# Transformer stack: latent attention, MLPs, conformer, forget-gate attention and SwiGLU

A Trainium2 kernel in Tile, and a series of changes to it. Each change is traced through the code, then its result is given.

The kernel runs the layers for 512 tokens with activations held feature-major, 128 features per partition block and tokens along the free dimension. `Weights` streams weight loads by DMA and splits each block into a high and a low F32R part, so `mm3` forms each product as three matmuls that accumulate in PSUM; up to nine `W` blocks are resident. Activations live in 32 `P` slots, scratch in 9 `S` slots and matmul results in 8 PSUM banks, each recycled when its last reader is done. `boundary` ends a sublayer: in two column halves, `LA` and `LB`, it finishes the output tiles, normalises them, adds them to the residual `x`, prepares the next input `h` and starts the next layer's matmuls. Tracked data dependencies order the engines, and explicit edges keep activation-table loads in place.

## The inputs

The reference program's inputs, by name, type and shape:

~~~text
x: float32 [1, 512, 1024]
positions: int32 [1, 512]
sandwich_gains: float32 [2, 4, 1024]
even_w_in: float32 [1, 1024, 2208]
even_sc_kernel: float32 [1, 3, 512]
even_q_norm: float32 [1, 384]
even_w_uq: float32 [1, 384, 768]
even_kv_norm: float32 [1, 256]
even_w_ukv: float32 [1, 256, 1024]
even_w_out: float32 [1, 1024, 1024]
odd_w_pw1: float32 [1, 1024, 2048]
odd_b_pw1: float32 [1, 2048]
odd_w_dw: float32 [1, 31, 1024]
odd_b_dw: float32 [1, 1024]
odd_ln_g: float32 [1, 1024]
odd_ln_b: float32 [1, 1024]
odd_w_pw2: float32 [1, 1024, 1024]
odd_b_pw2: float32 [1, 1024]
mlp_w1: float32 [2, 1024, 4096]
mlp_w2: float32 [2, 4096, 1024]
meta_tokens_2: float32 [16, 1024]
norm1_w_2: float32 [1, 1024]
w_in_2: float32 [1, 1024, 2056]
b_fgate_2: float32 [1, 8]
q_norm_w_2: float32 [1, 64]
k_norm_w_2: float32 [1, 64]
w_pool_2: float32 [1, 4, 128, 128]
pool_scale_2: float32 [1, 512]
w_out_2: float32 [1, 1024, 1024]
norm2_w_2: float32 [1, 1024]
w_gate_2: float32 [1, 1024, 2816]
w_up_2: float32 [1, 1024, 2816]
w_down_2: float32 [1, 2816, 1024]
~~~

## The kernel

This version passes the check below. Parts that the changes do not touch are left out, as marked.

~~~python
import math
import numpy as np
import concourse.bacc as bacc
import concourse.bass as bass
import concourse.tile as tile
from concourse import mybir
from concourse.act_sets import SETS
from concourse.bass_utils import run_bass_kernel_spmd
F32 = mybir.dt.float32
F32R = mybir.dt.float32r
BF16 = mybir.dt.bfloat16
I32 = mybir.dt.int32
AF = mybir.ActivationFunctionType
OP = mybir.AluOpType
AX = mybir.AxisListType
PSUM = bass.MemoryType.PSUM
DRAM = bass.MemoryType.DRAM
T = 512
D = 1024
KD = D // 128
META = 16
EPS = 1e-6
FF2 = 2816
NF2 = FF2 // 128
CHUNKS = [range(0, 8), range(8, 15), range(15, 22)]
NEG = -1e30
MAGIC = 12582912.0
C1, C2, C3 = 6.28125, 0.0019353071693331003, 1.0253131677018246e-11
CONV = "VVVVEEEE"
MIX = 10
TICK2 = (4, 1)
EVEN_ODD = [c for c in range(8) if CONV[c] == "E"]
LN_ORDER = (0, 1, 2, 3, 4, 5, 6, 7)
# ... lines 34 to 41 left out
u1 u1 up0 q2 q2 um1 ue0 u1 S nc1 ut1 q2 k2 S up1 m1 k2 m1 S S R1 q3 q2 Y S km2 Y S Y ue1 k2 q3 q3 k2 Y um2 S nb2 q3
u2 u2 S mv2 u2 Y u2 nc2 S m2 ut2 Y up2 S m2 Y k3 S S Y R2 k3 k3 Y km3 k3 ue2 S Y Y v1 nb3 v1 mv3 S nc3 Y S v1 v1 v1
e1 u3 S m3 S u3 e1 Y u3 Y m3 Y um3 Y R3 S p0 Y u3 ut3 S Y S up3 ue3 S Y S Y S S Y p1 p2 p3 Y Y Y
"""
WO2_K = (4, 5, 6, 7, 0, 1, 2, 3)
NP, NS, NW = 32, 9, 9
WARM = 11
TICK = (6, 3)
AK = 7
HK = 2
LA = slice(0, 256)
TABLES = [s.name for s in SETS]
EXP_LN, LN = "natural_log_exp_and_others", "natural_log"
RSQRT, TRIG = "abs_reciprocal_sqrt_and_small", "trig_and_small"
SIGMOID, SILU = "sigmoid_and_others", "silu_and_others"
LB = slice(256, 512)
def vec_layout():
    cols, n = {}, 0
    for name, width in (("g", 64), ("sc", 12), ("qn", 3), ("kvn", 2), ("bp1", 16), ("dw", 248),
                        ("bdw", 8), ("lng", 8), ("lnb", 8), ("bp2", 8), ("n1", 8), ("n2", 8),
                        ("qn2", 1), ("kn2", 1), ("ps", 4), ("ifr", 1), ("sgn", 1), ("bd2", 2 * len(EVEN_ODD))):
        cols[name] = n
        n += width
    return cols, n
def make_plan():
    p = []
    def kin(name, c, ks):
        p.extend((name, k, c, 128) for k in ks)
    def kouter(tiles, ks=range(8)):
        p.extend((name, k, t, 128) for k in ks for name, t in tiles)
# ... lines 72 to 92 left out
    for c in range(2, 8):
        kin("pw1", c, range(8))
        kin("pw1", 8 + c, range(8))
    for i in range(2 * len(EVEN_ODD)):
        kin("taps", i, range(16))
    kouter([("pw2", t) for t in range(4)])
# ... lines 99 to 125 left out
def steps(order):
    for s in order.split():
        name, _, n = s.partition("*")
        for _ in range(int(n or 1)):
            yield name
def pieces(order, use):
    use = {name: list(u) for name, u in use.items()}
    return sum([use[name].pop(0) for name in steps(order) if use.get(name)], [])
# ... lines 134 to 151 left out
def host_arrays(a):
# ... lines 153 to 158 left out
    w2 = f("w_in_2")[0]
    flat = lambda m: m.reshape(m.shape[0], -1)
    dw, bdw = f("odd_w_dw")[0], f("odd_b_dw")[0]
    halves = [slice(128 * c + 64 * g, 128 * c + 64 * g + 64) for c in EVEN_ODD for g in range(2)]
# ... lines 163 to 188 left out
    vec = np.concatenate([
# ... lines 190 to 194 left out
        np.tile(f("q_norm_w_2")[0], 2)[:, None], np.tile(f("k_norm_w_2")[0], 2)[:, None],
        col(f("pool_scale_2")[0]),
        np.tile(ifr, 8)[:, None],
        np.tile(np.repeat(np.array([-1.0, 1.0], np.float32), 16), 4)[:, None],
    ] + [np.tile(bdw[r], 2)[:, None] for r in halves], 1)
# ... lines 200 to 206 left out
    }
def size(cols):
    return cols.stop - cols.start
class Weights:
    AHEAD = 4
    RAW = 3
    def __init__(self, prog, blob, raw_pool, w_pool):
        self.prog, self.nc, self.blob, self.raw_pool, self.w_pool = prog, prog.nc, blob, raw_pool, w_pool
        self.loads, self.blocks, self.loc, off = [], [], {}, 0
        for load in pack(make_plan()):
            start = 0
            for blk in load:
                c = 0
                for name, k, t, w in blk:
                    self.loc[name, k, t] = (len(self.blocks), c, w)
                    c += w
                self.blocks.append((len(self.loads), start, c))
                start += c
            self.loads.append((off, start))
            off += 128 * start
        self.raw, self.w, self.ndma, self.nsplit, self.cur = {}, {}, 0, 0, -1
        self.on_pool = range(self.loc["pw1", 7, 9][0] + 1, self.loc["pw2", 0, 0][0])
    def dma(self):
        off, cols = self.loads[self.ndma]
        r = self.raw_pool.tile([128, 1024], F32, name="raw")
        self.nc.sync.dma_start(out=r[:, :cols], in_=bass.AP(
            tensor=self.blob.tensor, offset=self.blob.offset + off, ap=[[cols, 128], [1, cols]]))
        self.raw[self.ndma] = r
        self.ndma += 1
    def advance(self, b):
        nc = self.nc
        while self.nsplit <= min(b + self.AHEAD, len(self.blocks) - 1):
            load, start, cols = self.blocks[self.nsplit]
            while self.ndma <= min(load + self.RAW - 1, len(self.loads) - 1):
                self.dma()
            w = self.w_pool.tile([128, 2, T], F32R, name="W")
            r = self.raw[load][:, start:start + cols]
            nc.scalar.activation(out=w[:, 0, :cols], in_=r, func=AF.Copy)
            eng = nc.gpsimd if self.nsplit in self.on_pool else nc.vector
            eng.tensor_sub(out=w[:, 1, :cols], in0=r, in1=w[:, 0, :cols].bitcast(F32))
            self.w[self.nsplit] = w
            self.nsplit += 1
    def more(self, limit):
        if self.nsplit < min(self.cur + 1 + limit, len(self.blocks)):
            self.advance(self.nsplit - self.AHEAD)
    def __call__(self, name, k, t):
        b, c, n = self.loc[name, k, t]
        if b > self.cur:
            self.cur = b
            self.advance(b)
        w = self.w[b]
        return w[:, 0, c:c + n], w[:, 1, c:c + n]
class Program:
# ... lines 260 to 268 left out
    def P(self):
        return self.ppool.tile([128, 2, T], F32R, name="P")
    def S(self):
        return self.spool.tile([128, 544], F32, name="S")
    def PS(self):
        return self.psum.tile([128, T], F32, name="ps")
    def pairs(self, n=4):
        tiles = [self.ppool.tile([128, 2, T], F32, name="P") for _ in range(n)]
        return [tiles[i // 2][:, i % 2] for i in range(2 * n)]
    def wide(self, dtype):
        return self.ppool.tile([128, 2, T], dtype, name="P").rearrange("p a b -> p (a b)")
    def v(self, name, i=0):
        c = self.V[name] + i
        return self.vec[:, c:c + 1]
    def move(self, eng, out, src):
        eng.dma_start(out=out.bitcast(F32), in_=src.bitcast(F32))
    def tick(self, n, n2):
        for qs, num in ((self.bg, n), (self.bg2, n2)):
            for i in range(num):
                while qs and not qs[0]:
                    qs.pop(0)
                if not qs:
                    break
                q = qs[1] if i % 2 and len(qs) > 1 and qs[1] else qs[0]
                q.pop(0)()
    def drain(self):
        while any(self.bg) or any(self.bg2):
            self.tick(2, 1)
    def mm3(self, ps, w, x, first, last):
        mm = self.nc.tensor.matmul
        mm(ps, w[0], x[0], start=first, stop=False)
        mm(ps, w[0], x[1], start=False, stop=False)
        mm(ps, w[1], x[0], start=False, stop=last)
    def units(self, name, t, xs, ks=None):
        ks = list(range(len(xs))) if ks is None else list(ks)
        def unit(i, k):
            def f(ps, cols=slice(0, T)):
                self.mm3(ps, self.W(name, k, t), (xs[i][:, 0, cols], xs[i][:, 1, cols]), i == 0, i == len(ks) - 1)
            return f
        return [unit(i, k) for i, k in enumerate(ks)]
    def gemm(self, ps, name, t, xs, ks=None):
        for f in self.units(name, t, xs, ks):
            f(ps)
    def kouter(self, names, h, ps=None, cols=slice(0, T), hooks=None, extra=None, ks=None):
        if ps is None:
            ps = [self.PS() for _ in names]
        ks = range(len(h)) if ks is None else ks
        for j, k in enumerate(ks):
            for i, (n, t) in enumerate(names):
                w = self.W(n, k, t)
                self.mm3(ps[i][:, cols], w, (h[j][:, 0, cols], h[j][:, 1, cols]), j == 0, j == len(ks) - 1)
                if extra:
                    extra(i, k, w)
            if hooks and j in hooks:
                hooks[j]()
        return ps
    def split(self, p, src, scale=None, cols=T, rows=slice(0, 128)):
        nc = self.nc
        cols = cols if isinstance(cols, slice) else slice(0, cols)
        hi, lo = p[rows, 0, cols], p[rows, 1, cols]
        if scale is None:
            nc.scalar.activation(out=hi, in_=src, func=AF.Copy)
            nc.vector.tensor_sub(out=lo, in0=src, in1=hi.bitcast(F32))
        else:
            self.head = nc.scalar.activation(out=hi, in_=src, func=AF.Copy, scale=scale).ins
            nc.vector.scalar_tensor_tensor(out=lo, in0=src, scalar=scale, in1=hi.bitcast(F32),
                                           op0=OP.mult, op1=OP.subtract)
        return p
    def rsqrts(self, jobs, dst=None):
        nc = self.nc
        qs = [self.S()[:out.shape[0], :out.shape[1]] for _, _, out in jobs]
        if self.norm_set == RSQRT:
            for s, n, out in jobs:
                self.fn(RSQRT, out=out, in_=s, func=AF.Abs_reciprocal_sqrt, scale=1.0 / n,
                        bias=self.eps[:out.shape[0]])
        else:
            for (s, n, out), q in zip(jobs, qs):
                self.fn(EXP_LN, out=q, in_=s, func=AF.Ln, scale=1.0 / n, bias=self.eps[:out.shape[0]])
            for (s, n, out), q in zip(jobs, qs):
                self.fn(EXP_LN, out=out, in_=q, func=AF.Exp, scale=-0.5)
        stt = nc.vector.scalar_tensor_tensor
        for (s, n, out), q in zip(jobs, qs):
            stt(out=q, in0=s, scalar=n * EPS, in1=out, op0=OP.add, op1=OP.mult)
        for (s, n, out), q in zip(jobs, qs):
            stt(out=q, in0=q, scalar=-0.5 / n, in1=out, op0=OP.mult, op1=OP.mult)
        for (s, n, out), q in zip(jobs, qs):
            stt(out=out if dst is None else dst, in0=q, scalar=1.5, in1=out, op0=OP.add, op1=OP.mult)
    def rsqrt(self, s, n, out, dst=None):
        self.rsqrts([(s, n, out)], dst)
        return out
    def after(self, later, earlier):
        self.tc.add_manual_dep(later, earlier.name, mybir.DependencyInfo(
            mybir.DependencyClass.NoSync, mybir.DependencyReason.DATA), reason="table set")
    def tables(self, name):
        if name == self.table_set:
            return
        self.table_set, before, self.table_fns, self.table_load = name, self.table_fns, [], None
        if name in TABLES:
            self.table_load = self.nc.scalar.add_instruction(mybir.InstLoadActFuncSet(
                name=self.nc.get_next_instruction_name(), engine=mybir.EngineType.Activation,
                act_func_set_id=TABLES.index(name), ins=[], outs=[])).ins
            for f in before:
                self.after(self.table_load, f)
    def fn(self, name, **args):
        self.tables(name)
        ins = self.nc.scalar.activation(**args).ins
        if self.table_load is not None:
            self.after(ins, self.table_load)
        self.table_fns.append(ins)
    def colsum(self, acc, cols=T):
        p = self.split(self.P(), acc, cols=cols)
        ps = self.PS()
        self.nc.tensor.matmul(ps[:, :cols], self.ones, p[:, 0, :cols], start=True, stop=False)
        self.nc.tensor.matmul(ps[:, :cols], self.ones, p[:, 1, :cols], start=False, stop=True)
        return ps
    def square_into(self, acc, src, first, eng=None):
        nc = self.nc
        if first:
            nc.scalar.activation(out=acc, in_=src, func=AF.Square)
        else:
            t = self.S()[:, :src.shape[-1]]
            nc.scalar.activation(out=t, in_=src, func=AF.Square)
            (eng or nc.vector).tensor_add(out=acc, in0=acc, in1=t)
    def rstd_acc(self, acc, n):
        ps = self.colsum(acc)
        return self.rsqrt(ps, n, self.S()[:, :T])
    def consts(self):
        nc, cp = self.nc, self.cpool
        g0 = cp.tile([128, 48], F32, name="pad0")
        nc.vector.memset(g0[:, 0:1], 0.0)
        self.vec = cp.tile([128, self.nv], F32, name="vec")
        nc.sync.dma_start(out=self.vec, in_=self.ap["vec"])
        self.eps = cp.tile([128, 1], F32, name="eps")
        nc.vector.memset(self.eps, EPS)
        self.halfpi = cp.tile([128, 1], F32, name="halfpi")
        nc.vector.memset(self.halfpi, math.pi / 2)
        self.ones = cp.tile([128, 128], F32R, name="ones")
        nc.vector.memset(self.ones.bitcast(F32), 1.0)
        self.onesf = cp.tile([128, 128], F32, name="onesf")
        nc.vector.memset(self.onesf, 1.0)
    def late_consts(self):
        nc, cp = self.nc, self.cpool
        g = nc.gpsimd
        self.ident = cp.tile([128, 128], F32, name="ident")
# ... lines 413 to 415 left out
        self.bd = cp.tile([128, 128], F32R, name="bd")
# ... lines 417 to 419 left out
        self.identb = cp.tile([128, 128], BF16, name="identb")
# ... lines 421 to 423 left out
        self.negq = cp.tile([128, 128], BF16, name="negq")
# ... lines 425 to 427 left out
        self.negk = cp.tile([128, 128], BF16, name="negk")
# ... lines 429 to 433 left out
        self.negt = cp.tile([128, 32], BF16, name="negt")
# ... lines 435 to 437 left out
        self.fold = cp.tile([128, 32], F32R, name="fold")
        g.tensor_add(out=self.fold, in0=self.ident[:, :32], in1=self.ident[:, 32:64])
        self.bfg = cp.tile([8, 1], F32, name="bfg")
        g.dma_start(out=self.bfg, in_=self.ap["bfg"].rearrange("(p o) -> p o", o=1))
    def load_x(self, eng):
        x = self.pairs()
        for k in range(8):
            eng.dma_start(out=x[k], in_=self.ap["xT"][128 * k:128 * k + 128, :])
        return x
    def angles(self):
        nc = self.nc
        V = nc.vector
        pi = self.spool.tile([128, 544], I32, name="S")[:, :T]
# ... lines 451 to 469 left out
    def pair_split(self, even, odd, src):
        nc = self.nc
        for p, r in ((even, slice(0, 64)), (odd, slice(64, 128))):
            nc.scalar.activation(out=p[r, 0], in_=src[r], func=AF.Copy)
        for p, r in ((even, slice(0, 64)), (odd, slice(64, 128))):
            nc.vector.tensor_sub(out=p[r, 1], in0=src[r], in1=p[r, 0].bitcast(F32))
# ... lines 476 to 547 left out
    def normalise(self, e, o):
        nc = self.nc
        V, A = nc.vector, nc.scalar
# ... lines 551 to 562 left out
        def score(n, j):
            if j == 0:
                jobs.append(job(n))
            jobs[n][0][j]()
        def value(n, j):
            jobs[n][1][j]()
            if n % 2 and j == nslots - 1:
                ys.append(self.normalise(jobs[n - 1][2]["ps"], jobs[n][2]["ps"]))
        slots = [(n, j) for n in range(8) for j in range(nslots)]
        return ([lambda t=t: score(*t) for t in slots], [lambda t=t: value(*t) for t in slots])
    def play(self, order, ops):
        for name in steps(order):
            ops[name].pop(0)()
        assert not any(ops.values())
    def parts(self, name, t, xs, done, ks=None, step=2):
        us = self.units(name, t, xs, ks)
        box = []
        def part(a):
            def f():
                if a == 0:
                    box.append(self.PS())
                for u in us[a:a + step]:
                    u(box[0])
                if a + step >= len(us):
                    done(box[0])
            return f
        return [part(a) for a in range(0, len(us), step)]
    def mla(self, first):
        nc = self.nc
        V, A, G, mm = nc.vector, nc.scalar, nc.gpsimd, nc.tensor.matmul
        W = self.W
# ... lines 594 to 619 left out
        self.neg_rows = [self.cpool.tile([8, 128], F32R, name=f"negr{i}") for i in range(2)]
# ... lines 621 to 634 left out
        ya = []
        def latent_norm(acc, tiles, n, name):
            r = self.rstd_acc(acc, n)
            for i, t in enumerate(tiles):
                V.scalar_tensor_tensor(out=lat[t], in0=lat[t], scalar=self.v(name, i), in1=r,
                                       op0=OP.mult, op1=OP.mult)
                qk_p[t] = self.split(self.P(), lat[t])
# ... lines 642 to 655 left out
            def last(zb):
                V.tensor_mul(out=z["t"], in0=zb, in1=z["t"])
                ya.append(self.split(self.P(), z["t"]))
# ... lines 659 to 661 left out
        def key_rope():
            V.tensor_mul(out=zr[64:128], in0=zr[64:128], in1=cs[64:128])
            A.activation(out=cs[64:96], in_=zr[96:128], func=AF.Copy)
            V.tensor_add(out=zr[64:96], in0=zr[64:96], in1=cs[64:96])
            box["kr"] = self.split(self.P(), zr[64:96], rows=slice(64, 96))
# ... lines 667 to 678 left out
        ROW = (96, 0)
# ... lines 680 to 696 left out
        def two(g):
            return slice(2 * (g % 2), 2 * (g % 2) + 2)
        def query(g):
            ps = self.PS()
            self.gemm(ps, "qn", g, qk_p[:3])
            self.pair_split(*qs[two(g)], ps)
        def key(g):
            ps = self.PS()
            self.gemm(ps, "kn", g, qk_p[3:])
            self.pair_split(*ks[two(g)], ps)
        def rope(g):
            for i, r0 in enumerate((64, 32)):
                hd, q = 2 * g + i, qs[two(g)][i]
                G.memset(q[ROW[i]:ROW[i] + 1, 0].bitcast(F32), 0.0)
                for c in range(2):
                    self.move(G if c else nc.sync, q[r0 + 16 * c:r0 + 16 * c + 16], rp[c][16 * hd:16 * hd + 16])
        def v_block(g, b):
            if b % 2 == 0:
                vps[g, b // 2] = self.PS()
            ps = vps[g, b // 2][:, 256 * (b % 2):256 * (b % 2) + 256]
            for k in range(2):
                xk = qk_p[3 + k][:, :, 128 * b:128 * b + 128]
                self.mm3(ps, (xk[:, 0], xk[:, 1]), W("v", k, g), k == 0, k == 1)
        def v_evac(g, b):
            o = vt[b][1]
            src = vps[g, b // 2][:, 256 * (b % 2):256 * (b % 2) + 256].rearrange("p (h d) -> p h d", d=64)
            A.activation(out=o[0][:, :, 0, :], in_=src, func=AF.Copy)
            V.tensor_sub(out=o[1][:, :, 0, :], in0=src, in1=o[0][:, :, 0, :].bitcast(F32))
        mxs = {}
        def maxima(g, i):
            if i == 0:
                mxs[g] = self.S()
            mx, s = mxs[g], 2 * (g % 2) + i
            for b in range(4):
                ps = self.PS()
                mm(ps, qs[s][:, 0, 128 * b:128 * b + 128], ks[s][:, 0], start=True, stop=True)
                V.tensor_reduce(out=mx[:, 4 * i + b:4 * i + b + 1], in_=ps, op=OP.max, axis=AX.X)
        def rows(g):
            self.max_rows(mxs[g], qs[2 * (g % 2):2 * (g % 2) + 2], ROW)
        def job(n):
            s, c = n % 4, 128 * (n % 4) - 64 * (n % 2)
            def slot(j):
                cs = slice(128 * j, 128 * j + 128)
                kh, kl = ks[s][:, 0, cs], ks[s][:, 1, cs]
                return [(((kh, 0), (kh, 1), (kl, 0)), 0, None,
                         lambda: (vt[j][0][:, 0, c:c + 128], vt[j][0][:, 1, c:c + 128]))]
            return self.head_jobs(qs[s], [slot(j) for j in range(4)], scale, ("AV", "VP", "AV", "VP"))
        m = []
        def out_tile(o):
            if o % 2 == 0:
                m.extend(self.pairs(1))
            ps = self.PS()
            self.gemm(ps, "wo", o, ya, range(4))
            A.activation(out=m[o], in_=ps, func=AF.Copy)
        S, Y = self.head_ops(job, yb, 4)
# ... lines 752 to 764 left out
        x = self.load_x(nc.gpsimd)
        acc = self.S()[:, :T]
        ps5 = self.kouter([("wo", o) for o in range(5)], yb, ks=range(4, 8))
        for o in range(5):
            V.tensor_add(out=m[o], in0=ps5[o], in1=m[o])
            self.square_into(acc, m[o], o == 0)
        y = ya + yb
        def evac(ps, o, cols):
            A.activation(out=m[o][:, cols], in_=ps, func=AF.Copy)
        last = [(o, self.units("wo", o, y), evac) for o in range(5, 8)]
        return self.boundary(x, m, acc, last, 1, ("g", 16), first)
    def boundary(self, x, m, acc, last, gi, nxt, first, extra=None):
        nc = self.nc
        V, A, G, mm = nc.vector, nc.scalar, nc.gpsimd, nc.tensor.matmul
        self.norm_set = RSQRT
        self.tables(RSQRT)
        r, tm, acc2 = self.PS(), self.PS(), self.S()[:, :T]
        h = []
        sq = {}
        def evac(i, ps, cols):
            o, _, f = last[i]
            f(ps[:, cols], o, cols)
            if i < 2:
                self.square_into(acc[:, cols], m[o][:, cols], False)
            else:
                sq[0] = self.S()[:, :256]
                A.activation(out=sq[0], in_=m[o][:, cols], func=AF.Square)
        def tile(i, cols, part=slice(0, None), ps=None):
            ps = ps or self.PS()
            for f in last[i][1][part]:
                f(ps[:, cols], cols)
            return ps
        def sums(cols):
            ps = self.PS()[:, :sq[0].shape[-1]]
            mm(ps, self.onesf, acc[:, cols], start=True, stop=False)
            mm(ps, self.onesf, sq[0], start=False, stop=True)
            return ps
        def update(k, cols):
            if cols is LA:
                h.append(self.P())
            t = tm[:, cols]
            V.scalar_tensor_tensor(out=t, in0=m[k][:, cols], scalar=self.v("g", 8 * gi + k),
                                   in1=r[:, cols], op0=OP.mult, op1=OP.mult)
            V.tensor_add(out=x[k][:, cols], in0=t, in1=x[k][:, cols])
        def update2(k, cols):
            self.split(h[k], x[k][:, cols], self.v(nxt[0], nxt[1] + k), cols=cols)
            self.W.more(8)
        def updates(ks, cols):
            ks = list(ks)
            update(ks[0], cols)
            for a, b in zip(ks, ks[1:] + [None]):
                if b is not None:
                    update(b, cols)
                update2(a, cols)
        for i in range(3):
            ps = tile(i, LA)
            evac(i, ps, LA)
        pb = [tile(0, LB, slice(0, 5))]
        s = sums(LA)
        tile(0, LB, slice(5, None), pb[0])
        self.rsqrt(s, D, self.S()[:, :size(LA)], r[:, LA])
        updates(range(4), LA)
        for i in (1, 2):
            pb.append(tile(i, LB))
        for i in range(3):
            evac(i, pb[i], LB)
        box = {}
        def hook():
            box["s"] = sums(LB)
            updates(range(4, 8), LA)
            self.rsqrt(box["s"], D, self.S()[:, :size(LB)], r[:, LB])
            updates(range(8), LB)
            for k in range(8):
                self.square_into(acc2[:, LA], x[k][:, LA], k == 0)
            for k in range(8):
                self.square_into(acc2[:, LB], x[k][:, LB], k == 0)
        ps = self.kouter(first, h, None, LA, {HK: hook}, extra and extra[0], range(8))
        self.kouter(first, h, ps, LB, None, extra and extra[1])
        return x, h, ps, lambda: self.rstd_acc(acc2, D)
    def mlp(self, d, x, h, ps4, rs, gi, nxt, first, extra=None, mid=None):
        nc = self.nc
        V, A = nc.vector, nc.scalar
        m = None
        macc = None
        for c in range(4):
            if c == 1 and mid:
                mid()
            hid = []
            def evac(*zs):
                ts = [self.S()[:, :T] for _ in zs]
                for z, t in zip(zs, ts):
                    V.scalar_tensor_tensor(out=t, in0=z, scalar=0.0, in1=rs, op0=OP.max, op1=OP.mult)
                for t in ts:
                    A.activation(out=t, in_=t, func=AF.Square)
                    hid.append(self.split(self.P(), t))
            for f in range(4 if c == 0 else 8 * c, 8 * c + 8):
                z = self.PS()
# ... lines 862 to 868 left out
            for o in range(5 if c == 3 else 8):
# ... lines 870 to 875 left out
                if c == 3:
                    if o == 0:
                        macc = self.S()[:, :T]
                    self.square_into(macc, m[o], o == 0)
        def evac(ps, o, cols):
            V.tensor_add(out=m[o][:, cols], in0=ps, in1=m[o][:, cols])
        last = [(o, self.units(f"w2{d}", o, hid, range(24, 32)), evac) for o in range(5, 8)]
        return self.boundary(x, m, macc, last, gi, nxt, first, extra)
    def conformer(self, x, h, ps4, rs, first):
        nc = self.nc
        V, A, G, mm, W = nc.vector, nc.scalar, nc.gpsimd, nc.tensor.matmul, self.W
        vv = self.pairs()
        late, mixed = [], []
        def conv_dve(c, up, dst, taps, bias):
            box = {}
            def tap(t):
                w, u = self.v("dw", 31 * c + t), up[:, t:t + T]
                if t == taps[0]:
                    acc = box["acc"] = self.PS()
                    if bias:
                        V.tensor_scalar(out=acc, in0=u, scalar1=w, scalar2=self.v("bdw", c), op0=OP.mult, op1=OP.add)
                    else:
                        V.tensor_scalar(out=acc, in0=u, scalar1=w, scalar2=None, op0=OP.mult)
                else:
                    acc = box["acc"]
                    V.scalar_tensor_tensor(out=dst if dst is not None and t == taps[-1] else acc, in0=u, scalar=w,
                                           in1=acc, op0=OP.mult, op1=OP.add)
            return [lambda t=t: tap(t) for t in taps], box
        def conv_pool(c, up, dst, taps):
            def tap(t):
                w, u = self.v("dw", 31 * c + t), up[:, t:t + T]
                if t == taps[0]:
                    A.activation(out=dst, in_=u, func=AF.Identity, scale=w, bias=self.v("bdw", c))
                    return
                p = self.S()[:, :T]
                A.activation(out=p, in_=u, func=AF.Copy, scale=w)
                G.tensor_add(out=dst, in0=dst, in1=p)
            return [lambda t=t: tap(t) for t in taps]
        def conv_pe(c, u):
            n = self.split(self.P(), u).rearrange("p l (t f) -> p f l t", f=2)
            x = [self.wide(F32R)[:, :544].rearrange("p (l t) -> p l t", l=2) for _ in range(2)]
            for i in range(2):
# ... lines 918 to 920 left out
                for o, f, t in ((slice(0, 64), 1, 8), (slice(64, 128), 0, 7)):
                    A.activation(out=x[i][o, :, t:t + 256], in_=n[r, f], func=AF.Copy)
            late.append((c, x))
        def run_pe():
            for i, (c, x) in enumerate(late):
                sums = self.PS().rearrange("p (h t) -> p h t", h=2)
                for g in range(2):
                    for s in range(16):
                        self.mm3(sums[:, g], W("taps", s, 2 * i + g), (x[g][:, 0, s:s + 256], x[g][:, 1, s:s + 256]),
                                 s == 0, s == 15)
                        if s % 8 == 7:
                            self.tick(*TICK2)
                out = vv[c].rearrange("p (t f) -> p f t", f=2)
                for g in range(2):
                    for b in range(2):
                        r = slice(64 * b, 64 * b + 64)
                        A.activation(out=out[64 * g:64 * g + 64, b], in_=sums[r, g], func=AF.Identity,
                                     bias=self.v("bd2", 2 * i + g)[r])
        def glu(c, za, zg):
            a, g = self.S()[:, :T], self.S()[:, :T]
            V.tensor_mul(out=g, in0=zg, in1=rs)
            V.tensor_mul(out=a, in0=za, in1=rs)
            self.fn(SIGMOID, out=g, in_=g, func=AF.Sigmoid, bias=self.v("bp1", 8 + c))
            if CONV[c] == "E":
                V.scalar_tensor_tensor(out=a, in0=a, scalar=self.v("bp1", c), in1=g, op0=OP.add, op1=OP.mult)
                return conv_pe(c, a)
            up = self.wide(F32)
            G.memset(up[:, 0:15], 0.0)
            G.memset(up[:, 527:542], 0.0)
            V.scalar_tensor_tensor(out=up[:, 15:527], in0=a, scalar=self.v("bp1", c), in1=g,
                                   op0=OP.add, op1=OP.mult)
            if CONV[c] == "P":
                self.bg2.append(conv_pool(c, up, vv[c], range(31)))
            elif CONV[c] == "V":
                self.bg.append(conv_dve(c, up, vv[c], range(31), True)[0])
            else:
                self.bg2.append(conv_pool(c, up, vv[c], range(MIX)))
                taps, part = conv_dve(c, up, None, range(MIX, 31), False)
                self.bg.append(taps)
                mixed.append((c, part))
# ... lines 961 to 972 left out
            self.gemm(zg, "pw1", 8 + c, h)
            glu(c, za, zg)
            self.tick(*TICK)
        run_pe()
        self.drain()
        for c, part in mixed:
            V.tensor_add(out=vv[c], in0=part["acc"], in1=vv[c])
        self.tables(RSQRT)
        order = LN_ORDER
        mean = [self.PS()[:, :256] for _ in range(2)]
        def means(i):
            for c in order:
                mm(mean[i], self.onesf, vv[c][:, (LA, LB)[i]], start=c == order[0], stop=c == order[-1])
        means(0)
        h2 = [self.P() for _ in range(8)]
        sq = [self.PS()[:, :256] for _ in range(2)]
        mus = {}
        def squares(i, cs):
            cols = (LA, LB)[i]
            if i not in mus:
                mus[i] = self.S()[:, :256]
                A.activation(out=mus[i], in_=mean[i], func=AF.Copy, scale=1.0 / D)
            for c in cs:
                V.tensor_sub(out=vv[c][:, cols], in0=vv[c][:, cols], in1=mus[i])
                t = self.S()[:, :256]
                A.activation(out=t, in_=vv[c][:, cols], func=AF.Square)
                mm(sq[i], self.onesf, t, start=c == 0, stop=c == 7)
        def normal(i):
            cols = (LA, LB)[i]
            r = self.S()[:, :256]
            self.rsqrt(sq[i], D, r)
            self.tables(SILU)
            for c in range(8):
                y = vv[c][:, cols]
                V.tensor_mul(out=y, in0=y, in1=r)
                self.fn(SILU, out=y, in_=y, func=AF.Silu, scale=self.v("lng", c), bias=self.v("lnb", c))
                self.split(h2[c], y, cols=cols)
        squares(0, range(8))
        means(1)
        normal(0)
        for _ in range(4):
            self.W.more(8)
        hooks = {j: lambda j=j: squares(1, (2 * j, 2 * j + 1)) for j in range(3)}
        hooks[3] = lambda: (squares(1, (6, 7)), normal(1))
        m = self.pairs()
        macc = self.S()[:, :T]
        def evac(z, o, cols=slice(0, T)):
            A.activation(out=m[o][:, cols], in_=z, func=AF.Identity, bias=self.v("bp2", o))
        ps4 = self.kouter([("pw2", t) for t in range(4)], h2, None, LA, hooks)
        self.kouter([("pw2", t) for t in range(4)], h2, ps4, LB)
        for o in range(5):
            if o < 4:
# ... lines 1025 to 1028 left out
            evac(z, o)
            self.square_into(macc, m[o], o == 0)
        last = [(o, self.units("pw2", o, h2), evac) for o in range(5, 8)]
        return self.boundary(x, m, macc, last, 5, ("g", 48), first)
    def meta_norm(self):
        nc = self.nc
        V, A = nc.vector, nc.scalar
        cp = self.cpool
        mt = self.S()[:, :128].rearrange("p (k t) -> p k t", t=META)
        nc.gpsimd.dma_start(out=mt, in_=self.ap["metaT"].rearrange("(k p) t -> p k t", p=128))
        sq = self.S()[:, :128]
        A.activation(out=sq, in_=mt.rearrange("p k t -> p (k t)"), func=AF.Square)
        for w in (64, 32, 16):
            V.tensor_add(out=sq[:, :w], in0=sq[:, :w], in1=sq[:, w:2 * w])
        ps = self.colsum(sq[:, :META], cols=META)
        r = self.rsqrt(ps[:, :META], D, self.S()[:, :META])
        self.hm = cp.tile([128, 8, 64], F32R, name="hm")
        nc.gpsimd.memset(self.hm.bitcast(F32), 0.0)
        for k in range(8):
            V.scalar_tensor_tensor(out=mt[:, k], in0=mt[:, k], scalar=self.v("n1", k), in1=r,
                                   op0=OP.mult, op1=OP.mult)
        A.activation(out=self.hm[:, :, :META], in_=mt, func=AF.Copy)
        V.tensor_sub(out=self.hm[:, :, 32:32 + META], in0=mt, in1=self.hm[:, :, :META].bitcast(F32))
        self.mn = [cp.tile([128, 2, 128], F32R, name=f"mn{i}") for i in range(3)]
        for p in self.mn:
            nc.gpsimd.memset(p.bitcast(F32), 0.0)
    def meta_unit(self, ps, w, k):
        mm = self.nc.tensor.matmul
        if k:
            mm(ps[:32], self.hm[:, k, :32], w[1], start=False, stop=False)
        mm(ps, self.hm[:, k], w[0], start=k == 0, stop=k == 7)
        if not k:
            mm(ps[:32], self.hm[:, k, :32], w[1], start=False, stop=False)
    def forget_first(self):
        box = []
        def unit(i, k, w):
            if i % 2:
                if not box:
                    box.extend([self.PS()[:64] for _ in range(2)])
                self.meta_unit(box[i // 2][:, :128], w, k)
        return box, (None, unit)
    def forget(self, x, h, ps4, rs, pm2):
        nc = self.nc
# ... lines 1072 to 1074 left out
        keep = self.dram.tile([D, T], F32, name="keep")
        for k in range(8):
            nc.sync.dma_start(out=keep[128 * k:128 * k + 128, :], in_=x[k])
        rcol = cp.tile([128, 4], F32, name="rcol")
        ctail = cp.tile([40, 2, 32], F32R, name="ctail")
        po, yb, pooled = [], [], {}
        half, km = {}, {}
        ROW = (64, 0)
        quad = lambda a: a.rearrange("p (a c) -> p a c", c=128)
        def fresh(q, k, i):
            r, z = ROW[i], slice(64, 128) if i == 0 else slice(0, 64)
            for p, one in ((q, -1.0), (k, 1.0)):
                G.memset(p[z, 0].bitcast(F32), 0.0)
                G.memset(p[r:r + 5, 0].bitcast(F32), one)
        qs, ks = [], []
        def two_heads():
            for i in range(2):
                qs.append(self.P())
                ks.append(self.P())
                fresh(qs[-1], ks[-1], i)
        kt = cp.tile([128, 4, 2, 32], F32R, name="kt")
# ... lines 1096 to 1106 left out
        def tails():
            G.memset(kt.bitcast(F32), 0.0)
            for hd in range(4):
                r = ROW[hd % 2]
                G.memset(kt[r:r + 5, hd, 0].bitcast(F32), 1.0)
# ... lines 1112 to 1132 left out
        def forget_rows(c):
# ... lines 1134 to 1145 left out
            return cq, ck
        def moves(g, eng):
            for i, r in enumerate(ROW):
                hd, s = 2 * g + i, 2 * (g % 2) + i
# ... lines 1150 to 1177 left out
        def meta_turn(p):
            ps = self.PS()[:, :32]
            mm(ps, p[:, 0], self.fold, start=True, stop=False)
            mm(ps, p[:, 1], self.fold, start=False, stop=True)
            return ps
        def meta_part(name, k0, t):
            pm = self.PS()[:64, :128]
            for k in range(8):
                self.meta_unit(pm, W(name, k, t), k)
            return pm
# ... lines 1188 to 1244 left out
        def rows(g):
            mx, s = mxs[g], 2 * (g % 2)
            V.tensor_max(out=mx[:, :8], in0=mx[:, :8], in1=mx[:, 8:16])
            self.max_rows(mx, qs[s:s + 2], ROW)
# ... lines 1249 to 1256 left out
        def v_meta(g):
            ps = vps[g, 2] = self.PS()[:64, :256]
            for k in range(8):
                self.meta_unit(ps, W("vv", k, g), k)
        def v_evac(g, *blocks):
            heads = lambda a: a.rearrange("p (h d) -> p h d", d=64)
            todo = []
# ... lines 1264 to 1286 left out
            def v(j):
                return lambda: (vt[j][0][:, 0, c:c + 128], vt[j][0][:, 1, c:c + 128])
            def part(j):
                if j == 4:
                    return [(kt[:, s, pl], pl) for pl in range(2)], 480, self.negt, v(4)
                cs = slice(128 * j, 128 * j + 128)
                return ([(k[:, pl, cs], pl) for pl in range(2)], max(128 * j - 32, 0),
                        self.negk[:, 32 if j == 0 else 0:], v(j))
# ... lines 1295 to 1297 left out
        def u_meta(c):
            pm = meta_part("uu", 0, c)
            self.split(self.mn[2], pm, cols=128, rows=slice(0, 64))
        def u_turn(c):
            ps = meta_turn(self.mn[2])
            u = us[c] = self.S()
            A.activation(out=u[:, :META], in_=ps[:, :META], func=AF.Copy)
# ... lines 1305 to 1318 left out
        def u_end(c):
            u, src = us.pop(c)
            V.scalar_tensor_tensor(out=u[:, META:META + T], in0=src[:, META:META + T], scalar=1.0 / (2, 4, 8, 16)[c],
                                   in1=u[:, META:META + T], op0=OP.mult, op1=OP.subtract)
            pooled[c] = self.split(self.P(), u[:, META:META + T])
        zu = {}
        def u_parts(c):
            def done(ps):
                zu[c] = ps
            return self.parts("uu", c, h, done)
        def pool_out(c):
            ps = self.PS()
            self.gemm(ps, "pool", 0, [pooled[c]], [c])
            po.append(self.split(self.P(), ps, self.v("ps", c)))
        def qk(g, i):
            return self.parts("w2in", 4 * i + g, h, lambda z: norm1(g, z))
        def k_meta(g):
            meta_key(g, meta_part("w2in", 0, 4 + g))
        def gate_log():
            box["c"] = forget_log(pf, pg)
        def gate_sum():
            box["c"] = forget_sum(*box["c"])
        def gate_rows():
            box["c"] = forget_rows(box["c"])
        def token_scales():
            pr = self.PS()
            for b in range(4):
                mm(pr[:, b:b + 1], rs[:, 128 * b:128 * b + 128], self.ident[:, 0:1], start=True, stop=True)
            V.tensor_copy(out=rcol, in_=pr[:, :4])
# ... lines 1348 to 1350 left out
        S, Y = self.head_ops(job, yb, 3)
# ... lines 1352 to 1376 left out
        def evac(ps, o):
            V.tensor_add(out=x[o], in0=ps, in1=x[o])
            hh.append(self.split(self.P(), x[o], self.v("n2", o)))
            self.square_into(acc, x[o], o == 0, G)
# ... lines 1381 to 1388 left out
    def swiglu(self, x, h, rs):
        nc = self.nc
        V, A = nc.vector, nc.scalar
        for i, ch in enumerate(CHUNKS):
            hid = []
            def evac(zg, zu):
                a, b = self.S()[:, :T], self.S()[:, :T]
                V.tensor_mul(out=a, in0=zg, in1=rs)
                self.fn(SILU, out=a, in_=a, func=AF.Silu)
                V.tensor_mul(out=b, in0=zu, in1=rs)
                V.tensor_mul(out=a, in0=a, in1=b)
                hid.append(self.split(self.P(), a))
# ... lines 1401 to 1425 left out
    def dump(self, x):
        for o in range(8):
            self.nc.sync.dma_start(out=self.ap["out"][128 * o:128 * o + 128, :], in_=x[o])
# ... lines 1429 to 1448 left out
def build(arrays, stop=None):
    nc = bacc.Bacc("TRN2", target_bir_lowering=False, num_devices=1)
    ap = {}
    for name, a in arrays.items():
        ap[name] = nc.dram_tensor(f"in_{name}", a.shape, mybir.dt.from_np(a.dtype), kind="ExternalInput").ap()
    ap["out"] = nc.dram_tensor("out_0", (D, T), F32, kind="ExternalOutput").ap()
    with tile.TileContext(nc) as tc:
        with tc.tile_pool(name="c", bufs=1) as cp, tc.tile_pool(name="p", bufs=NP) as pp, \
                tc.tile_pool(name="s", bufs=NS) as sp, tc.tile_pool(name="ps", bufs=8, space=PSUM) as psp, \
                tc.tile_pool(name="d", bufs=1, space=DRAM) as dp, tc.tile_pool(name="pad", bufs=1) as pad, \
                tc.tile_pool(name="r", bufs=3) as rp, tc.tile_pool(name="w", bufs=NW) as wp:
            nc.vector.memset(pad.tile([128, 32], F32, name="pad")[:, 0:1], 0.0)
            Program(tc, ap, (cp, pp, sp, psp, dp, rp, wp), stop).run()
    return nc
def kernel(**inputs):
    arrays = host_arrays(inputs)
    nc = build(arrays)
    r = run_bass_kernel_spmd(nc, [{f"in_{n}": a for n, a in arrays.items()}], core_ids=[0])
    return np.ascontiguousarray(r.results[0]["out_0"].T)[None]
~~~

## The check

Each version is built for the chip and then run in the instruction-level simulator with its race detector on. The run must end, and the outputs must be finite and agree with the reference within bounds. A version can fail by a data race (a PSUM bank conflict among them), a semaphore race, a deadlock, NaN or inf, wrong values, a read of memory that it has not written, or a refusal by the build. The simulator fills memory that was never written with NaN and refuses most reads of bytes that still belong to an earlier tile. Tile gives a tile its slot at its first write; tiles of one tag take their slots in the order in which the code first writes them, while other ready work may be reordered; a deadlock over slots is found when the kernel is built.

## Change 1, to the kernel above

~~~diff
--- before.py
+++ after.py
@@ -224,6 +224,7 @@
                 start += c
             self.loads.append((off, start))
             off += 128 * start
+        self.limit = len(self.blocks)
         self.raw, self.w, self.ndma, self.nsplit, self.cur = {}, {}, 0, 0, -1
         self.on_pool = range(self.loc["pw1", 7, 9][0] + 1, self.loc["pw2", 0, 0][0])
     def dma(self):
@@ -235,7 +236,7 @@
         self.ndma += 1
     def advance(self, b):
         nc = self.nc
-        while self.nsplit <= min(b + self.AHEAD, len(self.blocks) - 1):
+        while self.nsplit <= min(b + self.AHEAD, len(self.blocks) - 1, self.limit):
             load, start, cols = self.blocks[self.nsplit]
             while self.ndma <= min(load + self.RAW - 1, len(self.loads) - 1):
                 self.dma()
@@ -247,7 +248,7 @@
             self.w[self.nsplit] = w
             self.nsplit += 1
     def more(self, limit):
-        if self.nsplit < min(self.cur + 1 + limit, len(self.blocks)):
+        if self.nsplit < min(self.cur + 1 + limit, len(self.blocks), self.limit + 1):
             self.advance(self.nsplit - self.AHEAD)
     def __call__(self, name, k, t):
         b, c, n = self.loc[name, k, t]
@@ -934,8 +935,11 @@
                 for g in range(2):
                     for b in range(2):
                         r = slice(64 * b, 64 * b + 64)
-                        A.activation(out=out[64 * g:64 * g + 64, b], in_=sums[r, g], func=AF.Identity,
-                                     bias=self.v("bd2", 2 * i + g)[r])
+                        o, bias = out[64 * g:64 * g + 64, b], self.v("bd2", 2 * i + g)[r]
+                        if g and i == len(late) - 1:
+                            V.tensor_scalar(out=o, in0=sums[r, g], scalar1=bias, scalar2=None, op0=OP.add)
+                        else:
+                            A.activation(out=o, in_=sums[r, g], func=AF.Identity, bias=bias)
         def glu(c, za, zg):
             a, g = self.S()[:, :T], self.S()[:, :T]
             V.tensor_mul(out=g, in0=zg, in1=rs)
@@ -1008,10 +1012,12 @@
                 self.fn(SILU, out=y, in_=y, func=AF.Silu, scale=self.v("lng", c), bias=self.v("lnb", c))
                 self.split(h2[c], y, cols=cols)
         squares(0, range(8))
+        W.limit = len(W.blocks)
+        W.more(4)
         means(1)
         normal(0)
-        for _ in range(4):
-            self.W.more(8)
+        for _ in range(7):
+            W.more(8)
         hooks = {j: lambda j=j: squares(1, (2 * j, 2 * j + 1)) for j in range(3)}
         hooks[3] = lambda: (squares(1, (6, 7)), normal(1))
         m = self.pairs()
~~~

The change adds a cap `limit` to weight prefetching, issues more `W.more` calls around `means(1)` and `normal(0)`, and moves the last conv bias additions from the scalar to the vector engine. Two things are to be checked: whether every `W` tile the extra calls split takes a slot whose earlier readers are already issued, and whether `V.tensor_scalar` pairs the rows of `sums`, `bias` and `o` as before.

`__call__` runs `advance(b)` when it raises `cur`, so after `run_pe` either `nsplit` is at least `cur + 5` or no block is left. `W.more(4)` asks for `nsplit < cur + 5` and splits nothing. `W.more(8)` splits one block while `nsplit < cur + 9`, so at most four of the seven calls act. `self.limit` is `len(self.blocks)` at both assignments and lowers no `min`. Blocks `cur` to `cur + 8` are nine, equal to `NW`; the last takes the slot of `cur - 1`. The next weights read are `pw2`, listed after `taps`, so that slot's readers are already issued.

With `g` equal to 1, `sums[r, g]` and `bias` both start at row 64·b, and `o` covers rows 64 to 127. Counted within these slices, row p of each input meets row p of the other and lands in row 64 + p. `np.tile(bdw[r], 2)` gives both halves the same biases. `Identity` at scale 1 and `OP.add` form the same sum. Accesses to the shared bank by the two engines are serialised by dependency tracking, so both places hold.

Verdict: it passes the check.

Result: the version passed the check.

## Change 2, to the kernel above

~~~diff
--- before.py
+++ after.py
@@ -48,13 +48,15 @@
 WARM = 11
 TICK = (6, 3)
 AK = 7
+XA = ()
+XB = (0, 1, 2, 4)
 HK = 2
 LA = slice(0, 256)
 TABLES = [s.name for s in SETS]
 EXP_LN, LN = "natural_log_exp_and_others", "natural_log"
 RSQRT, TRIG = "abs_reciprocal_sqrt_and_small", "trig_and_small"
 SIGMOID, SILU = "sigmoid_and_others", "silu_and_others"
-LB = slice(256, 512)
+LB = slice(272, 512)
 def vec_layout():
     cols, n = {}, 0
     for name, width in (("g", 64), ("sc", 12), ("qn", 3), ("kvn", 2), ("bp1", 16), ("dw", 248),
@@ -334,7 +336,7 @@
             nc.vector.scalar_tensor_tensor(out=lo, in0=src, scalar=scale, in1=hi.bitcast(F32),
                                            op0=OP.mult, op1=OP.subtract)
         return p
-    def rsqrts(self, jobs, dst=None):
+    def rsqrts(self, jobs):
         nc = self.nc
         qs = [self.S()[:out.shape[0], :out.shape[1]] for _, _, out in jobs]
         if self.norm_set == RSQRT:
@@ -352,9 +354,9 @@
         for (s, n, out), q in zip(jobs, qs):
             stt(out=q, in0=q, scalar=-0.5 / n, in1=out, op0=OP.mult, op1=OP.mult)
         for (s, n, out), q in zip(jobs, qs):
-            stt(out=out if dst is None else dst, in0=q, scalar=1.5, in1=out, op0=OP.add, op1=OP.mult)
-    def rsqrt(self, s, n, out, dst=None):
-        self.rsqrts([(s, n, out)], dst)
+            stt(out=out, in0=q, scalar=1.5, in1=out, op0=OP.add, op1=OP.mult)
+    def rsqrt(self, s, n, out):
+        self.rsqrts([(s, n, out)])
         return out
     def after(self, later, earlier):
         self.tc.add_manual_dep(later, earlier.name, mybir.DependencyInfo(
@@ -778,7 +780,7 @@
         V, A, G, mm = nc.vector, nc.scalar, nc.gpsimd, nc.tensor.matmul
         self.norm_set = RSQRT
         self.tables(RSQRT)
-        r, tm, acc2 = self.PS(), self.PS(), self.S()[:, :T]
+        r, acc2 = self.S()[:, :T], self.S()[:, :T]
         h = []
         sq = {}
         def evac(i, ps, cols):
@@ -787,25 +789,30 @@
             if i < 2:
                 self.square_into(acc[:, cols], m[o][:, cols], False)
             else:
-                sq[0] = self.S()[:, :256]
+                sq[0] = self.S()[:, :size(cols)]
                 A.activation(out=sq[0], in_=m[o][:, cols], func=AF.Square)
         def tile(i, cols, part=slice(0, None), ps=None):
             ps = ps or self.PS()
             for f in last[i][1][part]:
                 f(ps[:, cols], cols)
             return ps
-        def sums(cols):
-            ps = self.PS()[:, :sq[0].shape[-1]]
-            mm(ps, self.onesf, acc[:, cols], start=True, stop=False)
-            mm(ps, self.onesf, sq[0], start=False, stop=True)
+        def parts(cols):
+            return self.split(self.P(), acc[:, cols], cols=size(cols))[:, :, :size(cols)], sq[0]
+        def sums(p, s):
+            ps = self.PS()[:, :s.shape[-1]]
+            mm(ps, self.ones, p[:, 0], start=True, stop=False)
+            mm(ps, self.ones, p[:, 1], start=False, stop=False)
+            mm(ps, self.onesf, s, start=False, stop=True)
             return ps
         def update(k, cols):
             if cols is LA:
                 h.append(self.P())
-            t = tm[:, cols]
-            V.scalar_tensor_tensor(out=t, in0=m[k][:, cols], scalar=self.v("g", 8 * gi + k),
+            V.scalar_tensor_tensor(out=m[k][:, cols], in0=m[k][:, cols], scalar=self.v("g", 8 * gi + k),
                                    in1=r[:, cols], op0=OP.mult, op1=OP.mult)
-            V.tensor_add(out=x[k][:, cols], in0=t, in1=x[k][:, cols])
+            eng = V if k in (XA if cols is LA else XB) else G
+            ins = eng.tensor_add(out=x[k][:, cols], in0=x[k][:, cols], in1=m[k][:, cols]).ins
+            if eng is G:
+                self.last_update = ins
         def update2(k, cols):
             self.split(h[k], x[k][:, cols], self.v(nxt[0], nxt[1] + k), cols=cols)
             self.W.more(8)
@@ -820,22 +827,22 @@
             ps = tile(i, LA)
             evac(i, ps, LA)
         pb = [tile(0, LB, slice(0, 5))]
-        s = sums(LA)
+        s = sums(*parts(LA))
         tile(0, LB, slice(5, None), pb[0])
-        self.rsqrt(s, D, self.S()[:, :size(LA)], r[:, LA])
+        self.rsqrt(s, D, r[:, LA])
         updates(range(4), LA)
         for i in (1, 2):
             pb.append(tile(i, LB))
         for i in range(3):
             evac(i, pb[i], LB)
-        box = {}
+        box = {"p": parts(LB)}
         def hook():
-            box["s"] = sums(LB)
+            box["s"] = sums(*box["p"])
             updates(range(4, 8), LA)
-            self.rsqrt(box["s"], D, self.S()[:, :size(LB)], r[:, LB])
+            self.rsqrt(box["s"], D, r[:, LB])
             updates(range(8), LB)
             for k in range(8):
-                self.square_into(acc2[:, LA], x[k][:, LA], k == 0)
+                self.square_into(acc2[:, LA], x[k][:, LA], k == 0, G)
             for k in range(8):
                 self.square_into(acc2[:, LB], x[k][:, LB], k == 0)
         ps = self.kouter(first, h, None, LA, {HK: hook}, extra and extra[0], range(8))
@@ -979,27 +986,27 @@
             V.tensor_add(out=vv[c], in0=part["acc"], in1=vv[c])
         self.tables(RSQRT)
         order = LN_ORDER
-        mean = [self.PS()[:, :256] for _ in range(2)]
+        mean = [self.PS()[:, :size(cols)] for cols in (LA, LB)]
         def means(i):
             for c in order:
                 mm(mean[i], self.onesf, vv[c][:, (LA, LB)[i]], start=c == order[0], stop=c == order[-1])
         means(0)
         h2 = [self.P() for _ in range(8)]
-        sq = [self.PS()[:, :256] for _ in range(2)]
+        sq = [self.PS()[:, :size(cols)] for cols in (LA, LB)]
         mus = {}
         def squares(i, cs):
             cols = (LA, LB)[i]
             if i not in mus:
-                mus[i] = self.S()[:, :256]
+                mus[i] = self.S()[:, :size(cols)]
                 A.activation(out=mus[i], in_=mean[i], func=AF.Copy, scale=1.0 / D)
             for c in cs:
                 V.tensor_sub(out=vv[c][:, cols], in0=vv[c][:, cols], in1=mus[i])
-                t = self.S()[:, :256]
+                t = self.S()[:, :size(cols)]
                 A.activation(out=t, in_=vv[c][:, cols], func=AF.Square)
                 mm(sq[i], self.onesf, t, start=c == 0, stop=c == 7)
         def normal(i):
             cols = (LA, LB)[i]
-            r = self.S()[:, :256]
+            r = self.S()[:, :size(cols)]
             self.rsqrt(sq[i], D, r)
             self.tables(SILU)
             for c in range(8):
~~~

The change keeps `r` in SBUF, scales `m` in place, moves several additions to GpSimd, feeds `sums` a split of `acc`, and starts `LB` at column 272. Two things are to be checked: whether the `S` and `P` slots suffice for `r`, `acc2` and the tiles held in `box["p"]`, and whether `LA` and `LB` together write every column of `h`, `x` and `acc2` that is later read.

In `boundary`, no more than three of `acc`, `sq[0]`, `r`, `acc2` and the short-lived temporaries await a reader at one time, against `NS` = 9. `P` holds 4 tiles of `x`, 4 of `m`, 8 inputs of `last`, 8 of `h` and 2 from `parts`: 26 of 32. The slots suffice.

`LA` covers columns 0 to 255 and `LB` 272 to 511, together 496 of 512. The only writers of `acc2` are the two `square_into` loops in `hook`, over these halves, so columns 256 to 271 are never written. The returned `lambda: self.rstd_acc(acc2, D)` calls `colsum` with `cols=T`, and `split` there reads all 512 columns through `in_=src`.

The first `boundary`, with `mla`'s squares, first-writes fourteen `S` tiles before `acc2`, so its slot is a reused one and those 16 columns still belong to an earlier tile. The read is refused. `ps` has the same hole, but the matmuls in `boundary` touch only `LA` and `LB`, and scaling `ps` by `rs` must wait for this sum. A chip would sum stale bytes for 16 tokens.

Verdict: it reads memory that it has not written, or goes out of bounds.

Result: the version read memory that it had not written, or went out of bounds.

~~~text
RuntimeError: Attempt to read data for sbuf tensor S_2064 (id: 296) accessed memory that's potentially conflicting with
  - S_1932 (line 274, 
~~~

## Change 3, to the kernel above

~~~diff
--- before.py
+++ after.py
@@ -48,6 +48,8 @@
 WARM = 11
 TICK = (6, 3)
 AK = 7
+XA = ()
+XB = (0, 1, 2, 4)
 HK = 2
 LA = slice(0, 256)
 TABLES = [s.name for s in SETS]
@@ -334,7 +336,7 @@
             nc.vector.scalar_tensor_tensor(out=lo, in0=src, scalar=scale, in1=hi.bitcast(F32),
                                            op0=OP.mult, op1=OP.subtract)
         return p
-    def rsqrts(self, jobs, dst=None):
+    def rsqrts(self, jobs):
         nc = self.nc
         qs = [self.S()[:out.shape[0], :out.shape[1]] for _, _, out in jobs]
         if self.norm_set == RSQRT:
@@ -352,9 +354,9 @@
         for (s, n, out), q in zip(jobs, qs):
             stt(out=q, in0=q, scalar=-0.5 / n, in1=out, op0=OP.mult, op1=OP.mult)
         for (s, n, out), q in zip(jobs, qs):
-            stt(out=out if dst is None else dst, in0=q, scalar=1.5, in1=out, op0=OP.add, op1=OP.mult)
-    def rsqrt(self, s, n, out, dst=None):
-        self.rsqrts([(s, n, out)], dst)
+            stt(out=out, in0=q, scalar=1.5, in1=out, op0=OP.add, op1=OP.mult)
+    def rsqrt(self, s, n, out):
+        self.rsqrts([(s, n, out)])
         return out
     def after(self, later, earlier):
         self.tc.add_manual_dep(later, earlier.name, mybir.DependencyInfo(
@@ -778,7 +780,7 @@
         V, A, G, mm = nc.vector, nc.scalar, nc.gpsimd, nc.tensor.matmul
         self.norm_set = RSQRT
         self.tables(RSQRT)
-        r, tm, acc2 = self.PS(), self.PS(), self.S()[:, :T]
+        r, acc2 = self.S()[:, :T], self.S()[:, :T]
         h = []
         sq = {}
         def evac(i, ps, cols):
@@ -794,18 +796,23 @@
             for f in last[i][1][part]:
                 f(ps[:, cols], cols)
             return ps
-        def sums(cols):
-            ps = self.PS()[:, :sq[0].shape[-1]]
-            mm(ps, self.onesf, acc[:, cols], start=True, stop=False)
-            mm(ps, self.onesf, sq[0], start=False, stop=True)
+        def parts(cols):
+            return self.split(self.P(), acc[:, cols], cols=256), sq[0]
+        def sums(p, s):
+            ps = self.PS()[:, :256]
+            mm(ps, self.ones, p[:, 0, :256], start=True, stop=False)
+            mm(ps, self.ones, p[:, 1, :256], start=False, stop=False)
+            mm(ps, self.onesf, s, start=False, stop=True)
             return ps
         def update(k, cols):
             if cols is LA:
                 h.append(self.P())
-            t = tm[:, cols]
-            V.scalar_tensor_tensor(out=t, in0=m[k][:, cols], scalar=self.v("g", 8 * gi + k),
+            V.scalar_tensor_tensor(out=m[k][:, cols], in0=m[k][:, cols], scalar=self.v("g", 8 * gi + k),
                                    in1=r[:, cols], op0=OP.mult, op1=OP.mult)
-            V.tensor_add(out=x[k][:, cols], in0=t, in1=x[k][:, cols])
+            eng = V if k in (XA if cols is LA else XB) else G
+            ins = eng.tensor_add(out=x[k][:, cols], in0=x[k][:, cols], in1=m[k][:, cols]).ins
+            if eng is G:
+                self.last_update = ins
         def update2(k, cols):
             self.split(h[k], x[k][:, cols], self.v(nxt[0], nxt[1] + k), cols=cols)
             self.W.more(8)
@@ -820,22 +827,22 @@
             ps = tile(i, LA)
             evac(i, ps, LA)
         pb = [tile(0, LB, slice(0, 5))]
-        s = sums(LA)
+        s = sums(*parts(LA))
         tile(0, LB, slice(5, None), pb[0])
-        self.rsqrt(s, D, self.S()[:, :size(LA)], r[:, LA])
+        self.rsqrt(s, D, r[:, LA])
         updates(range(4), LA)
         for i in (1, 2):
             pb.append(tile(i, LB))
         for i in range(3):
             evac(i, pb[i], LB)
-        box = {}
+        box = {"p": parts(LB)}
         def hook():
-            box["s"] = sums(LB)
+            box["s"] = sums(*box["p"])
             updates(range(4, 8), LA)
-            self.rsqrt(box["s"], D, self.S()[:, :size(LB)], r[:, LB])
+            self.rsqrt(box["s"], D, r[:, LB])
             updates(range(8), LB)
             for k in range(8):
-                self.square_into(acc2[:, LA], x[k][:, LA], k == 0)
+                self.square_into(acc2[:, LA], x[k][:, LA], k == 0, G)
             for k in range(8):
                 self.square_into(acc2[:, LB], x[k][:, LB], k == 0)
         ps = self.kouter(first, h, None, LA, {HK: hook}, extra and extra[0], range(8))
~~~

The change moves `r` from PSUM to SBUF, drops `tm` by scaling `m` in place, gives several additions to GpSimd, and feeds `sums` a split of `acc`. Two things are to be checked: whether the `S` and `P` slots can hold `r`, `acc2` and the `parts` tiles until their last readers, and whether no later reader needs the unscaled `m[k]` columns that `update` overwrites.

`r` is first written by the `LA` `rsqrt` and last read in `updates(range(8), LB)`; `acc2` is first written after that, in `hook`. `acc` ends at `parts(LB)`, `sq[0]` ends at the `sums` of its half, and each other temporary ends within its own step, so at most three `S` tiles of `boundary` await a reader, against 9 slots. `P` holds 4 tiles of `x`, 4 of `m`, 8 inputs of `last`, 8 of `h` and 2 from `parts`: 26 of 32. Both pools can hold their tiles to the last reader.

`update` visits each `m[k]` half once: `range(4)` and `range(4, 8)` over `LA`, then `range(8)` over `LB`. The squares of a half are taken by the caller or by `evac` before that half is scaled. `evac` for `LB` writes columns 256 to 511, which no `LA` update touches, and `boundary` does not return `m`. No reader needs the unscaled values.

`x`, `m`, `acc2` and `t` are SBUF tiles, so GpSimd may add them; the Trainium skill's "PSUM — Partial Sum Buffer" bars that engine from PSUM. In the `rsqrts` calls of `boundary`, only `s` is in PSUM.

Verdict: it passes the check.

Result: the version passed the check.

## Change 4, on top of change 3

~~~diff
--- before.py
+++ after.py
@@ -51,12 +51,12 @@
 XA = ()
 XB = (0, 1, 2, 4)
 HK = 2
-LA = slice(0, 256)
+LA = slice(0, 272)
 TABLES = [s.name for s in SETS]
 EXP_LN, LN = "natural_log_exp_and_others", "natural_log"
 RSQRT, TRIG = "abs_reciprocal_sqrt_and_small", "trig_and_small"
 SIGMOID, SILU = "sigmoid_and_others", "silu_and_others"
-LB = slice(256, 512)
+LB = slice(272, 512)
 def vec_layout():
     cols, n = {}, 0
     for name, width in (("g", 64), ("sc", 12), ("qn", 3), ("kvn", 2), ("bp1", 16), ("dw", 248),
@@ -789,7 +789,7 @@
             if i < 2:
                 self.square_into(acc[:, cols], m[o][:, cols], False)
             else:
-                sq[0] = self.S()[:, :256]
+                sq[0] = self.S()[:, :size(cols)]
                 A.activation(out=sq[0], in_=m[o][:, cols], func=AF.Square)
         def tile(i, cols, part=slice(0, None), ps=None):
             ps = ps or self.PS()
@@ -797,11 +797,11 @@
                 f(ps[:, cols], cols)
             return ps
         def parts(cols):
-            return self.split(self.P(), acc[:, cols], cols=256), sq[0]
+            return self.split(self.P(), acc[:, cols], cols=size(cols))[:, :, :size(cols)], sq[0]
         def sums(p, s):
-            ps = self.PS()[:, :256]
-            mm(ps, self.ones, p[:, 0, :256], start=True, stop=False)
-            mm(ps, self.ones, p[:, 1, :256], start=False, stop=False)
+            ps = self.PS()[:, :s.shape[-1]]
+            mm(ps, self.ones, p[:, 0], start=True, stop=False)
+            mm(ps, self.ones, p[:, 1], start=False, stop=False)
             mm(ps, self.onesf, s, start=False, stop=True)
             return ps
         def update(k, cols):
@@ -986,27 +986,27 @@
             V.tensor_add(out=vv[c], in0=part["acc"], in1=vv[c])
         self.tables(RSQRT)
         order = LN_ORDER
-        mean = [self.PS()[:, :256] for _ in range(2)]
+        mean = [self.PS()[:, :size(cols)] for cols in (LA, LB)]
         def means(i):
             for c in order:
                 mm(mean[i], self.onesf, vv[c][:, (LA, LB)[i]], start=c == order[0], stop=c == order[-1])
         means(0)
         h2 = [self.P() for _ in range(8)]
-        sq = [self.PS()[:, :256] for _ in range(2)]
+        sq = [self.PS()[:, :size(cols)] for cols in (LA, LB)]
         mus = {}
         def squares(i, cs):
             cols = (LA, LB)[i]
             if i not in mus:
-                mus[i] = self.S()[:, :256]
+                mus[i] = self.S()[:, :size(cols)]
                 A.activation(out=mus[i], in_=mean[i], func=AF.Copy, scale=1.0 / D)
             for c in cs:
                 V.tensor_sub(out=vv[c][:, cols], in0=vv[c][:, cols], in1=mus[i])
-                t = self.S()[:, :256]
+                t = self.S()[:, :size(cols)]
                 A.activation(out=t, in_=vv[c][:, cols], func=AF.Square)
                 mm(sq[i], self.onesf, t, start=c == 0, stop=c == 7)
         def normal(i):
             cols = (LA, LB)[i]
-            r = self.S()[:, :256]
+            r = self.S()[:, :size(cols)]
             self.rsqrt(sq[i], D, r)
             self.tables(SILU)
             for c in range(8):
~~~

The change moves the boundary between `LA` and `LB` from column 256 to 272 and replaces fixed widths of 256 with `size(cols)` or the operand's own width. Two things are to be checked: whether `p`, `sq[0]` and the PSUM slice in `sums` have one width in each half, and whether every tile in `squares` and `normal` matches the columns of its half.

`size(LA)` is 272 and `size(LB)` is 240, which add up to `T` = 512 with no gap. `evac(2, ...)` makes `sq[0]` with `size(cols)` columns before `parts` of that half returns it. `parts` splits `acc[:, cols]` into the first `size(cols)` columns of a `P` tile and slices the tile to them. `sums` cuts its PSUM tile to `s.shape[-1]`. All three operands are therefore 272 wide for `LA` and 240 for `LB`, below the 512 fp32 values of one bank.

In `conformer`, `mean` and `sq` are built over `(LA, LB)`, so index 0 is 272 wide and index 1 is 240. `mus[i]`, `t` and `r` take `size(cols)`, and they meet `vv[c][:, cols]`, `mean[i]` and `sq[i]` of the same index. `split(h2[c], y, cols=cols)` receives a slice and writes those very columns of `h2`.

The two `square_into` loops in `hook` write `acc2` over columns 0 to 271 and 272 to 511, so `rstd_acc` finds every column written. Each column passes through `update` once, and all widths agree.

Verdict: it passes the check.

Result: the version passed the check.

## Change 5, on top of change 4

~~~diff
--- before.py
+++ after.py
@@ -56,7 +56,7 @@
 EXP_LN, LN = "natural_log_exp_and_others", "natural_log"
 RSQRT, TRIG = "abs_reciprocal_sqrt_and_small", "trig_and_small"
 SIGMOID, SILU = "sigmoid_and_others", "silu_and_others"
-LB = slice(272, 512)
+LB = slice(256, 512)
 def vec_layout():
     cols, n = {}, 0
     for name, width in (("g", 64), ("sc", 12), ("qn", 3), ("kvn", 2), ("bp1", 16), ("dw", 248),
@@ -336,7 +336,7 @@
             nc.vector.scalar_tensor_tensor(out=lo, in0=src, scalar=scale, in1=hi.bitcast(F32),
                                            op0=OP.mult, op1=OP.subtract)
         return p
-    def rsqrts(self, jobs):
+    def rsqrts(self, jobs, dst=None):
         nc = self.nc
         qs = [self.S()[:out.shape[0], :out.shape[1]] for _, _, out in jobs]
         if self.norm_set == RSQRT:
~~~

The change sets the start of `LB` back to column 256 while `LA` still ends at 272, and gives `rsqrts` an optional `dst` argument again. Two things are to be checked: whether each column of `x`, `m`, `acc` and `vv` goes through its in-place updates exactly once, and whether `rsqrts` still leaves its result in the `out` that its callers read.

`LA` covers columns 0 to 271 and `LB` 256 to 511, so columns 256 to 271 lie in both. `update` overwrites `m[k]` with m·g·r and adds it to `x[k]`. The `LA` calls do this for all eight `k`; `updates(range(8), LB)` then scales the already scaled `m[k]` by g and the new `r` and adds it again. `evac` adds the squares of `m[5]` and `m[6]` to `acc` twice there, and `mlp`'s `evac` adds `ps` twice. In `conformer`, `normal(0)` puts `Silu` of `vv` through column 271 in place, and `normal(1)` does it again from column 256. The shared columns are updated twice.

`rsqrts` names `dst` only in its signature. Its last `stt` still writes `out=out`, and `rsqrt` returns that tile, so this place holds.

The widths, 272 and 256, agree because they all follow from `cols`, and no column is left unwritten, so the build and the memory rules are satisfied. `acc2` restarts at `k == 0`, but from a wrong `x`. Tokens 256 to 271 carry an extra branch term from the first `boundary` on, and the output disagrees with the reference.

Verdict: it gives wrong values.

Result: the version gave wrong values.

~~~text
output 0 (1, 512, 1024): relative error 2.453e-01 (under 2e-2 is asked for); farthest at (0, 268, 934): -17.02057456970215 for 17.468626022338867
~~~
